# A change to a kernel

A Trainium2 kernel in raw Bass. Each change is traced through the code before it is run; then its result is given, and at the end why.

## The inputs

From the reference program:

~~~python
D_MODEL = 1024
BATCH = 1
SEQ = 256
DEPTH = 2
CTX_LEN = 256
GRID_W = 64
MLA_HEADS = 4
QK_NOPE = 64
QK_ROPE = 32
V_DIM = 64
Q_LORA = 256
KV_LORA = 128
ATTN_W = MLA_HEADS * V_DIM
Q_BLOCK = 128
ROPE_BASE = 10000.0
AXIS_DIM = QK_ROPE // 2
AXIS_FREQS = AXIS_DIM // 2
CONV_W = 256
CONV_K = 31
FOURIER_W = 256
FOURIER_GROUPS = 4
FOURIER_GDIM = FOURIER_W // FOURIER_GROUPS
SGU_W = 256
SGU_GROUPS = 4
SGU_GDIM = SGU_W // SGU_GROUPS
CHUNK = 128
MIX_W = ATTN_W + CONV_W + FOURIER_W + SGU_W
Q_OFF = 0
KV_OFF = Q_OFF + Q_LORA
ROPE_OFF = KV_OFF + KV_LORA
CONV_OFF = ROPE_OFF + QK_ROPE
FOUR_OFF = CONV_OFF + 2 * CONV_W
SGU_OFF = FOUR_OFF + FOURIER_W
GATE_OFF = SGU_OFF + 2 * SGU_W
IN_DIM = GATE_OFF + MIX_W
RMS_EPS = 1e-6
LN_EPS = 1e-5
N_MIX_HEADS = 16
HEAD_DIM = D_MODEL // N_MIX_HEADS
N_HEADS_DIL = 6
DILATED_PAIRS = ((128, 1), (512, 4), (2048, 16))
N_HEADS_DIFF = 4
DIFF_QK_DIM = HEAD_DIM // 2
N_HEADS_SB = 6
D_IN = sum(IN_SIZES)
D_FF = 2816
NORM_EPS = 1e-6
def setup_inputs(seed=0):
    out = dict(first_inputs(seed))
    for name, value in second_inputs(seed + 1).items():
        if name != "x":
            out[name + "_2"] = value
    return out
def setup_inputs(seed=0):
    import zlib
    import numpy as np
    out = dict(_drawn_inputs(seed))
    spreads = {}
    factors = {'ctx': 4.5,
     'b_ada': 3.865,
     'norm_g': 5.325,
     'q_norm_g': 8.0,
     'kv_norm_g': 8.0,
     'conv_b': 8.0,
     'conv_ln_g': 8.0,
     'conv_ln_b': 35.131,
     'b_pw': 25.939,
     'b_fourier': 23.341,
     'sgu_ln_g': 8.0,
     'sgu_ln_b': 8.0,
     'diff_subln_gain_2': 14.577}
    for name, (base, spread) in spreads.items():
        noise = np.random.default_rng([zlib.crc32(name.encode()), seed]).standard_normal(out[name].shape)
        drawn = base * np.exp(spread * noise) if base else spread * noise
        out[name] = __import__('jax').numpy.asarray(drawn.astype(out[name].dtype))
    for name, factor in factors.items():
        out[name] = (out[name] * factor).astype(out[name].dtype)
    return out
~~~

## The kernel

This version passes the check below. Parts that the changes do not touch are left out, as marked.

~~~python
from contextlib import ExitStack
import numpy as np
import concourse.bass as bass
from concourse import mybir
F32 = mybir.dt.float32
F32R = mybir.dt.float32r
ACT = mybir.ActivationFunctionType
ALU = mybir.AluOpType
AXX = mybir.AxisListType.X
P = 128
D = 1024
KD = D // P
T = 256
# ... lines 14 to 24 left out
FG_DIM = 64
ADA_SLOTS = 12
WIN_SLOTS = [(416, 256), (672, 256), (0, 256), (256, 160), (928, 256), (1184, 256), (1440, 256),
# ... lines 28 to 34 stand in the diff
FFN_CHUNKS = FF // P
FFN_SLOTS = 3 * FFN_PAIRS
# ... lines 37 to 42 stand in the diff
        self.sems, self.counts = {}, {}
    def sem(self, stage):
        if stage not in self.sems:
            self.sems[stage] = self.ctx.enter_context(self.nc.semaphore(stage))
        return self.sems[stage]
    def done(self, stage, *key):
        s = self.sem(stage)
        self.counts[stage] = self.counts.get(stage, 0) + 1
        self.table[(stage,) + key] = self.counts[stage]
        return s, 1
    def at(self, stage, *key):
        return self.sem(stage), self.table.get((stage,) + key, 1)
def constants():
# ... lines 56 to 58 left out
    ident = np.eye(P, dtype=f)
# ... lines 60 to 63 left out
    scale = 1.0 / np.sqrt(T * FG_DIM)
# ... lines 65 to 70 left out
    rows = T // 64
# ... lines 72 to 76 left out
    for d in range(ROPE):
        ax, half, fr = d // 16, (d % 16) // 8, d % 8
# ... lines 79 to 111 left out
PB = projection_banks()
# ... lines 113 to 120 left out
YB = [{(t, h): 2 * t + h for t in range(4) for h in range(2)}, {(t, h): 4 + 2 * t + h for t in range(2) for h in range(2)}]
# ... lines 122 to 125 left out
for s, (_, kind, blocks) in enumerate(MIX_SLOTS):
# ... lines 127 to 132 left out
for _, kind, blocks, _ in PROJ2_AHEAD + PROJ2_STEPS:
    PB2.setdefault((kind, blocks[0]), 6 + len(PB2) % 2)
QKSC = [0.125] * 3 + [1.0] * 3 + [32 ** -0.5] * 2 + [1.0] * 2 + [0.125] * 3 + [1.0] * 3
SB_GROUPS = (range(0, 4), range(4, N_SB))
SB_OUT = (2, 3, 0)
UNIT_HEAD = list(range(N_DIL)) + [h for d in range(N_DIFF) for h in (None, N_DIL + d)]
def program(nc, I, out, table):
    ctx = ExitStack()
    with ctx:
        def sb(name, shape, scope=ctx, dt=F32):
            return scope.enter_context(nc.sbuf_tensor(name, shape, dt))
        M = Marks(nc, ctx, table)
        done, at = M.done, M.at
# ... lines 146 to 150 left out
        X = sb("residual", [P, 2, D])
        KB = sb("const_base", [P, C_END])
        vec = sb("vectors", [P, 3, P])
        vT = sb("vectors_T", [P, 3, P])
        ada = sb("ada", [P, 2, 24, 2])
        adag = sb("ada_gain", [P, KD, 2])
        stat = sb("stat", [P, 64])
# ... lines 158 to 160 left out
        pre_row = ytmp[:, :, :].rearrange("p a b -> p (a b)")
        lam_in = sb("lambda_in", [P, 2, 128])
        lamv = sb("lambda", [P, 2, 8])
        first = ctx.enter_context(ExitStack())
# ... lines 165 to 196 left out
        CG = carve(4 * SEGP).rearrange("p (j s n) -> p j s n", j=2, s=2)
# ... lines 198 to 201 left out
        U = carve(1024).rearrange("p (j n) -> p j n", j=2)
# ... lines 203 to 211 left out
        XN2 = sb("x_scaled_2", [P, 2, D])
        HX = sb("input_split", [P, KD, 2, T], dt=F32R)
        HH, HL = HX[:, :, 0, :], HX[:, :, 1, :]
        HBH = sb("hidden_high", [P, 2, T], dt=F32R)
        HBL = sb("hidden_low", [P, 2, T], dt=F32R)
        hbuf = sb("hidden", [P, 2, T])
        sgate = sb("silu_gate", [P, 2, T])
        gsum = sb("gate_sum", [P, 2, T])
# ... lines 220 to 231 left out
        ident, ones = KB[:, C_ID:C_ID + P], KB[:, C_ONES:C_ONES + P]
# ... lines 233 to 239 left out
        B = [ctx.enter_context(nc.psum_tensor(f"bank{i}", [P, 512], F32)) for i in range(8)]
        slot_loaded = [M.sem(f"slot{i}_loaded") for i in range(RING)]
        s_silu, s_h, s_hh, s_hl = (M.sem(n) for n in ("silu_ready", "hidden_ready", "hidden_high_ready", "hidden_low_ready"))
        s_gate, s_up = M.sem("gate_sum_ready"), M.sem("up_sum_ready")
        s_high, s_low, s_used = (M.sem(n) for n in ("unit_high_ready", "unit_low_ready", "unit_used"))
# ... lines 245 to 280 left out
        for kind, n in SITES:
            if kind == "ffn":
                add(("ffn", n), [None] * FFN_SLOTS)
            else:
                w = I["w_in_2"][n]
                two_part.update(len(SLOTS) + s for s, ((b0, b1), _, _) in enumerate(MIX_SLOTS) if b1 != b0 + 1)
                add(("win2", n), [colslot(w, P * b0, 256) if b1 == b0 + 1 else ((colslot(w, P * b0, P)[0], colslot(w, P * b1, P)[0]), P) for (b0, b1), _, _ in MIX_SLOTS])
                add(("wout2", n), [rows2(I["w_out_2"][n], s) for s in range(4)])
        UNITS2, unit_base = [], []
        for kind, n in SITES:
            unit_base.append(len(UNITS2))
            if kind == "ffn":
# ... lines 293 to 299 stand in the diff
        unit_base.append(len(UNITS2))
        last_unit = {m: U for U, (m, _, _) in enumerate(UNITS2)}
# ... lines 302 to 316 left out
        def rows(n):
            return slot(n).rearrange("p (r n) -> p r n", r=2)
        def step(v, j, per):
            return v if j is None else j * per + v
        def y_out(i, t, hf):
            return (s_used, unit_base[i + 1]) if (t, hf) == (1, 1) else at("y_ready", "site", i, t, hf)
        def unit_source(U):
            n, half, kind = UNITS2[U]
# ... lines 325 to 352 left out
        def _(sp):
            def fill(n, src, w):
                if n - RING in last_unit:
                    sp.wait_ge(s_low, last_unit[n - RING] + 1)
                elif n >= RING:
                    sp.wait_ge(*at(*LAST[n - RING]))
                if n in two_part:
                    for q in range(2):
                        sp.dma_start(cols(n)[:, :, q * P:(q + 1) * P], src[q]).then_inc(slot_loaded[n % RING], 16)
                    return
                dst = cols(n, w) if w else rows(n)
                sp.dma_start(dst, src).then_inc(slot_loaded[n % RING], 16)
            sp.dma_start(vec[:, 0, :], I["k_vec1"][0]).then_inc(M.sem("vec_loaded"), 16)
            sp.dma_start(vec[:, 1, :], I["k_vec1"][1]).then_inc(M.sem("vec_loaded"), 16)
            sp.dma_start(vec[:, 2, :], I["k_vec2"]).then_inc(M.sem("vec_loaded"), 16)
            sp.dma_start(KB[:, 0:C_DD], I["k_base"][:, 0:C_DD]).then_inc(M.sem("vec_loaded"), 16)
            n_first = base[("ffn", 0)]
            for n in range(n_first):
                fill(n, *SLOTS[n])
            def ffn(idx):
                g = I["w_ffn_gate_2"][idx // 2, idx % 2].rearrange("(k p) (i n) -> i p k n", p=P, n=256)
                u = I["w_ffn_up_2"][idx // 2, idx % 2].rearrange("(k p) (i n) -> i p k n", p=P, n=256)
                d = I["w_ffn_down_2"][idx // 2, idx % 2].rearrange("(i r p) n -> i p r n", r=2, p=P)
# ... lines 376 to 388 stand in the diff
                else:
                    for s in range(base[("win2", n)], base[("wout2", n)] + 4):
                        fill(s, *SLOTS[s])
            for t in range(2):
                for hf in range(2):
                    sp.wait_ge(*at("x_new", 5, t, hf))
                    cut = slice(hf * 512, (hf + 1) * 512)
                    sp.dma_start(out[0].rearrange("(t p) d -> t p d", p=P)[t][:, cut], X[:, t, cut]).then_inc(M.sem("stored"), 16)
            sp.wait_ge(M.sem("stored"), 64)
        SW = 7 * 16
        @block.gpsimd
        def _(pool):
            def load(dst, src, stage):
                pool.dma_start(dst, src).then_inc(M.sem(stage), 16)
# ... lines 403 to 455 left out
            load(gain_row[:, :], I["final_g"].partition_broadcast(P), "final_loaded")
            small_weights(0)
            layer(0)
# ... lines 459 to 465 stand in the diff
            load(alibi[:, :, :].rearrange("p h n -> p (h n)"), I["k_alibi"], "alibi_loaded")
            for i, (kind, n) in enumerate(SITES):
                if kind == "mix":
                    pool.wait_ge(M.sem("base_loaded"), 48)
                    for h in range(N_SB):
                        pool.wait_ge(*at("softplus_ready", n, h))
                        pool.tensor_tensor(ZP[:, h, :], ZP[:, h, :], full, ALU.mult).then_inc(*done("softplus_masked", n, h))
# ... lines 473 to 479 stand in the diff
        def _(act):
            A = act.activation
            for t in range(2):
                act.dma_start(X[:, t, :], I["x"][0].rearrange("(t p) d -> t p d", p=P)[t]).then_inc(M.sem("x_loaded"), 16)
            for t in range(2):
                act.dma_start(XC[:, t, :], I["ctx"][0].rearrange("(t p) d -> t p d", p=P)[t]).then_inc(M.sem("x_loaded"), 16)
            act.wait_ge(*at("vec_T", 0))
            act.wait_ge(*at("silu_zeroed"))
            A(CS[:, :, 0:2], vT[:, 0, R_C:R_C + 16].rearrange("p (v k) -> p k v", v=2), ACT.Silu).then_inc(*done("silu_c"))
# ... lines 489 to 520 left out
            def layer(L):
# ... lines 522 to 542 left out
                for j in range(2):
# ... lines 544 to 548 left out
                    src = B[PB[L]["a", j]][:, 0:nq].rearrange("p (s n) -> p s n", n=T)
# ... lines 550 to 625 left out
                def weights(i):
                    seg, h, par = UNITS[i] + (i % 2,)
# ... lines 628 to 637 left out
                UNITS = [(seg, h) for seg in range(nq // T) for h in range(HEADS)]
# ... lines 639 to 659 left out
            def high(U, j=None):
                act.wait_ge(*at_slot(UNITS2[U][0], j))
                if U >= SPLIT:
                    act.wait_ge(s_used, step(U - SPLIT + 1, j, 6))
                A(unit_in(WH, U), unit_source(U), ACT.Copy).then_inc(s_high, 1)
            layer(0)
# ... lines 666 to 672 stand in the diff
                    act.wait_ge(*x_half(1, t, hf))
                A(XN2[:, t, :], X[:, t, :], ACT.Square, accum_out=stat[:, t:t + 1]).then_inc(*done("final_squares", t))
                act.wait_ge(*at("final_squares", t))
                A(stat[:, 8 + t:9 + t], stat[:, t:t + 1], ACT.Sqrt, bias=eps[:, 0:1], scale=1.0 / D).then_inc(*done("final_root", t))
            def site_norm(i):
                for t in range(2):
                    for hf in range(2):
                        act.wait_ge(*(at("x_new", i - 1, t, hf) if i else at("final_scaled", t)))
                        A(unread, X[:, t, hf * 512:(hf + 1) * 512], ACT.Square, accum_out=stat[:, 2 * t + hf:2 * t + hf + 1]).then_inc(*done("sum_squares", "site", i, t, hf))
                        if hf == 0:
                            act.wait_ge(*at("sum_squares", "site", i, t, 0))
# ... lines 684 to 692 stand in the diff
                    for hf in range(2):
                        act.wait_ge(*y_out(i, t, hf))
                        A(unread, B[4 + 2 * t + hf][:, :], ACT.Square, accum_out=stat[:, 32 + 2 * t + hf:33 + 2 * t + hf]).then_inc(*done("y_squares", i, t, hf))
                        if hf == 0:
                            act.wait_ge(*at("y_squares", i, t, 0))
                            A(stat[:, 36 + t:37 + t], stat[:, 32 + 2 * t:33 + 2 * t], ACT.Identity, bias=e, scale=by).then_inc(*done("y_squares", i, t, "scaled"))
                    act.wait_ge(*at("y_squares", i, t, 1))
                    A(stat[:, 38 + t:39 + t], stat[:, 33 + 2 * t:34 + 2 * t], ACT.Sqrt, bias=stat[:, 36 + t:37 + t], scale=by).then_inc(*done("y_root", i, t))
            def ffn(i, n):
                f0 = n * FFN_CHUNKS
                def silu(par, ready, free):
                    act.wait_ge(s_gate, ready)
                    if free is not None:
                        act.wait_ge(s_h, free)
                    A(sgate[:, par, :], gsum[:, par, :], ACT.Silu).then_inc(s_silu, 1)
                def hidden_high(par, ready, used, j=None):
                    act.wait_ge(s_h, ready)
                    if used is not None:
                        act.wait_ge(s_used, step(used + 1, j, 6))
                    A(HBH[:, par, :], hbuf[:, par, :], ACT.Copy).then_inc(s_hh, 1)
# ... lines 713 to 715 left out
                hidden_high(0, f0 + 1, None)
                high(a + 7)
                high(a + 8)
                silu(1, f0 + 2, f0 if n else None)
                hidden_high(1, f0 + 2, None)
# ... lines 721 to 727 stand in the diff
                    hidden_high(0, step(f + 1, j, 2), a - 1, j)
                    for U in split[1:4]:
                        high(U, j)
                    silu(1, step(f + 2, j, 2), step(f, j, 2))
# ... lines 732 to 741 stand in the diff
                    if 1 not in tiles:
                        return
                    b = blocks[0]
                    if kind == "qk" and b % 2 == 0:
                        act.wait_ge(s_used, u0 + unit + 1)
                        A(FQ[:, b, :], B[PB2["qk", b]][:, 0:T], ACT.Copy, scale=QKSC[b]).then_inc(*done("qk_ready_act", n, b))
# ... lines 748 to 771 left out
                for group in SB_GROUPS:
# ... lines 773 to 775 left out
                    for h in group:
                        act.wait_ge(*at("z_part", "abs", n, h))
                        A(ZE[:, h, :], ZE[:, h, :], ACT.Exp, scale=-1.0).then_inc(*done("z_part", "exp", n, h))
# ... lines 779 to 793 stand in the diff
                        act.wait_ge(*at("lambda_part", "sums", m))
                        A(lamv[:, m, 2:4], lamv[:, m, 0:2], ACT.Exp).then_inc(*done("lambda_exp", m))
# ... lines 796 to 798 left out
        def _(dve):
            TS, STT, TTn, CP = dve.tensor_scalar, dve.scalar_tensor_tensor, dve.tensor_tensor, dve.tensor_copy
            dve.wait_ge(*at("vec_transposed"))
            CP(vT[:, :, :], B[0][:, 0:384].rearrange("p (b n) -> p b n", b=3)).then_inc(*done("vec_T", 0))
# ... lines 803 to 829 left out
            def layer(L):
# ... lines 831 to 951 left out
                UNITS = [(seg, h) for seg in range(nq // T) for h in range(HEADS)]
                def row_max(i):
                    seg, h, par = UNITS[i] + (i % 2,)
# ... lines 955 to 957 left out
                def row_scale(i):
                    seg, h, par = UNITS[i] + (i % 2,)
# ... lines 960 to 966 left out
                def gated_heads(p):
                    seg, j = UNITS[2 * p][0], UNITS[2 * p][1] // 2
                    src = B[4 + j][:, 0:T] if L == 0 else B[3][:, j * T:(j + 1) * T]
# ... lines 970 to 987 left out
                if L == 0:
                    split_low(23)
                    branch_low(0)
                    branch_low(1)
# ... lines 992 to 998 stand in the diff
                        dve.wait_ge(*at("y_ready", "b1", L, t, hf))
                        dve.wait_ge(*at("gate_row_ready", L, t // 2, hf))
# ... lines 1001 to 1004 left out
                        TTn(ytmp[:, hf, :], B[YB[L][t, hf]][:, :], GB[:, t // 2, hf * 512:(hf + 1) * 512], ALU.mult).then_inc(*done("out_scaled", "b1", L, t, hf))
                        if (t, hf) in ADDED[L]:
                            x = xt(t)[:, hf * 512:(hf + 1) * 512]
                            dve.wait_ge(*at("out_scaled", "b1", L, t, hf))
                            TTn(x, x, ytmp[:, hf, :], ALU.add).then_inc(*done("x_added", L, t, hf))
# ... lines 1010 to 1013 left out
            def conv_steps(L):
                nseg = 2 if L == 0 else 1
                for k in range(CONV_K):
                    for j in range(2):
                        accv = cacc[:, j, 0:nseg * T].rearrange("p (s n) -> p s n", n=T)
                        src = CG[:, j, 0:nseg, k:k + T]
# ... lines 1020 to 1027 left out
            def low(U, j=None):
                dve.wait_ge(s_high, step(U + 1, j, 6))
                TTn(unit_in(WL, U), unit_source(U), unit_in(WH, U).bitcast(F32), ALU.subtract).then_inc(s_low, 1)
# ... lines 1031 to 1038 left out
            def lambdas():
# ... lines 1040 to 1044 left out
                for m in range(2):
                    init = LAM_INIT[m]
                    dve.wait_ge(*at("lambda_exp", m))
                    STT(lamv[:, m, 4:5], lamv[:, m, 3:4], init, lamv[:, m, 2:3], ALU.subtract, ALU.subtract).then_inc(*done("lambda_part", "ready", m))
                    TS(lamv[:, m, 5:6], vT[:, 2, R_SUB + m:R_SUB + m + 1], 1.0 - init, None, ALU.mult).then_inc(*done("lambda_part", "gain", m))
            def site_norm(i):
                if i == 0:
                    dve.wait_ge(*at("final_scaled", 1))
                for t in range(2):
# ... lines 1054 to 1066 stand in the diff
                    dve.wait_ge(M.sem("gain_loaded"), 16 * (i + 1))
                    cut = slice(hf * 512, (hf + 1) * 512)
                    TTn(XN2[:, t, cut], B[4 + 2 * t + hf][:, :], gain_row[:, cut], ALU.mult).then_inc(*done("y_gained", i, t, hf))
                def update(t):
                    dve.wait_ge(*at("y_root", i, t))
                    sc = stat[:, 40 + t:41 + t]
                    dve.reciprocal(sc, stat[:, 38 + t:39 + t]).then_inc(*done("y_scale", i, t))
                    dve.wait_ge(*at("y_scale", i, t))
                    for hf in range(2):
# ... lines 1076 to 1087 stand in the diff
                    dve.wait_ge(s_used, step(used, j, 6))
                    dve.reduce_sum(gsum[:, par, :], B[2 * par][:, :].rearrange("p (h n) -> p n h", h=2), AXX).then_inc(s_gate, 1)
                def product(par, used, ready, j=None):
                    dve.wait_ge(s_used, step(used, j, 6))
                    dve.reduce_sum(hbuf[:, par, :], B[2 * par + 1][:, :].rearrange("p (h n) -> p n h", h=2), AXX).then_inc(s_up, 1)
                    dve.wait_ge(s_up, ready)
                    dve.wait_ge(s_silu, ready)
                    TTn(hbuf[:, par, :], hbuf[:, par, :], sgate[:, par, :], ALU.mult).then_inc(s_h, 1)
                def hidden_low(par, ready):
                    dve.wait_ge(s_hh, ready)
                    TTn(HBL[:, par, :], hbuf[:, par, :], HBH[:, par, :].bitcast(F32), ALU.subtract).then_inc(s_hl, 1)
# ... lines 1099 to 1103 left out
                low(a + 7)
                gate_sum(1, a + 3)
                low(a + 8)
                product(1, a + 4, f0 + 2)
                hidden_low(1, f0 + 2)
# ... lines 1109 to 1115 stand in the diff
                    product(0, a + 2, step(f + 1, j, 2), j)
                    hidden_low(0, step(f + 1, j, 2))
                    for U in split[1:3]:
                        low(U, j)
                    gate_sum(1, a + 4, j)
                    for U in split[3:4]:
                        low(U, j)
                    product(1, a + 5, step(f + 2, j, 2), j)
# ... lines 1124 to 1132 stand in the diff
                    if 1 not in tiles:
                        return
                    b = blocks[0]
                    if kind == "v":
                        dve.wait_ge(s_used, u0 + unit + 2)
                        src = B[PB2["v", b]][:, :].rearrange("p (t b n) -> p t b n", t=2, b=2)
# ... lines 1139 to 1194 left out
                for b in range(2):
# ... lines 1196 to 1199 left out
                    STT(OB2[:, b, :], OB2[:, b, :], lamv[:, n, 5:6], sgate[:, b, :], ALU.mult, ALU.mult).then_inc(*done("o_part", n, "normed", b))
                    dve.wait_ge(*at("o_part", n, "normed", b))
                    split_out(3 + b, OB2[:, b, :], "o_ready")
                for group in SB_GROUPS:
                    for h in group:
                        dve.wait_ge(*at("z_part", "ln", n, h))
                        STT(ZP[:, h, :], B[h % 4][:, 0:384], 0.0, ZE[:, h, :], ALU.max, ALU.add).then_inc(*done("softplus_ready", n, h))
# ... lines 1207 to 1220 stand in the diff
                (ffn if kind == "ffn" else mix)(i, n)
                site_tail(i)
        @block.tensor
        def _(pe):
            mm, tr = pe.matmul, pe.transpose
            readers = {b: [] for b in range(8)}
            def hand_over(b, *reads):
                old, readers[b] = readers[b], list(reads)
                return old
# ... lines 1230 to 1256 left out
            def three(o, lhs, rhs, start, stop):
                for m, (x, y) in enumerate(((0, 0), (0, 1), (1, 0))):
                    last = mm(o, lhs(x), rhs(y), start=start and m == 0, stop=stop and m == 2, skip_group_check=True)
                return last
# ... lines 1261 to 1267 left out
            def layer(L):
# ... lines 1269 to 1302 left out
                def project_split(name, j, u, reader):
                    key = (name,) if j is None else (name, j)
                    bank = PB[0][name if j is None else key]
# ... lines 1306 to 1324 left out
                def project(name, j, n, lhs, out_rows, ncol, reader, first=False):
# ... lines 1326 to 1329 left out
                    bank = PB[L][name if j is None else key]
# ... lines 1331 to 1523 left out
                UNITS = [(seg, h) for seg in range(nq // T) for h in range(HEADS)]
# ... lines 1525 to 1534 left out
                def transposes(i, qt):
                    seg, h = UNITS[i]
                    bank = 2 + qt if L == 0 else 2
# ... lines 1538 to 1543 left out
                def weighted(p):
                    seg, j = UNITS[2 * p][0], UNITS[2 * p][1] // 2
                    k0, nk = (0, 4) if seg == 0 else (2, 2)
                    bank, c = (4 + j, 0) if L == 0 else (3, j * T)
# ... lines 1548 to 1565 left out
                def out_row(s, r):
# ... lines 1567 to 1575 left out
                    for t in range(nt):
                        for hf in range(2):
                            final = s == 3 and r == 1
                            start = s == 0 and r == 0
                            o, tok, half = B[YB[L][t, hf]][:, :], slice(t * P, (t + 1) * P), slice(hf * 512, (hf + 1) * 512)
# ... lines 1581 to 1618 left out
                            out_row(s, r)
                for j in range(2):
                    pe.wait_ge(*at("attn_ready", L, nq // T - 1, j))
# ... lines 1622 to 1672 stand in the diff
                    pe.wait_ge(*at(*r))
                gate_up(0, a, f0 if n else None, None, i)
# ... lines 1675 to 1690 stand in the diff
                    U, b = u0 + unit, blocks[0]
                    if kind == "qk":
                        for r in hand_over(PB2[kind, b], ("qk_ready_act" if b % 2 == 0 else "qk_ready_dve", n, b)):
                            pe.wait_ge(*at(*r))
                        pe.wait_ge(s_low, U + 1)
                        feature_major(B[PB2[kind, b]][:, 0:T], U, i if unit == 0 else None).then_inc(s_used, 1)
                    else:
                        if 0 in tiles:
                            for r in hand_over(PB2[kind, b], ("v2_ready", n, b)):
                                pe.wait_ge(*at(*r))
                        pe.wait_ge(s_low, U + 2)
                        wide = [w[:, U % SPLIT:U % SPLIT + 2, :].rearrange("p u (k n) -> p k u n", k=8) for w in W]
                        for t in tiles:
                            o = B[PB2[kind, b]][:, t * T:(t + 1) * T].rearrange("p (u n) -> p u n", u=2)
                            for k in range(KD):
                                last = three(o, lambda x: H[x][:, k, t * P:(t + 1) * P], lambda y: wide[y][:, k], k == 0, k == KD - 1)
                        if 1 in tiles:
                            last.then_inc(s_used, 2)
# ... lines 1709 to 1721 left out
                def value(h, u):
# ... lines 1723 to 1726 left out
                    src = SS[:, u % 4, :]
# ... lines 1728 to 1760 left out
                    mm(b[:, T:384], FQ[p0:p0 + 64, kb, P:T], FQ[p0:p0 + 64, qb, P:T], start=False, stop=False, skip_group_check=True).then_inc(*done("z_ready", n, h))
                def less_sums(h):
# ... lines 1763 to 1778 stand in the diff
                    pe.wait_ge(*at("ob_part", "square", n, b))
                    for r in hand_over(4 + b, ("ob_part", "root", n, b)):
# ... lines 1781 to 1797 left out
                for h in range(N_SB):
# ... lines 1799 to 1802 left out
                    pe.wait_ge(*at("weight_ready", n, h))
                    pe.wait_ge(*at("v2_ready", n, 5))
# ... lines 1805 to 1812 stand in the diff
                site_norm(i)
                (ffn if kind == "ffn" else mix)(i, n)
INPUTS = ["x", "c", "ctx", "c_ctx", "w_ada", "w_in", "w_uq", "w_ukv", "w_pw", "w_fourier", "sgu_ln_g", "sgu_ln_b", "w_s", "b_s",
          "w_out", "final_g", "norm_gains_2", "w_ffn_gate_2", "w_ffn_up_2", "w_ffn_down_2", "w_in_2", "w_out_2", "diff_lambda_2"]
VECTORS = ["b_ada", "norm_g", "q_norm_g", "kv_norm_g", "conv_w", "conv_b", "conv_ln_g", "conv_ln_b", "b_pw", "b_fourier"]
def kernel(**inputs):
# ... lines 1819 to 1824 left out
    arrays = {n: _np.ascontiguousarray(a[n]) for n in INPUTS if n not in ("c", "c_ctx")}
    banks = []
    for L in range(2):
        rows = [a[n][L].reshape(-1, 128) for n in VECTORS] + [a["c"].reshape(-1, 128), a["c_ctx"].reshape(-1, 128)]
        rows.append(_np.zeros((128 - sum(r.shape[0] for r in rows), 128), _np.float32))
# ... lines 1830 to 1836 stand in the diff
        nc = _bacc.Bacc("TRN2", target_bir_lowering=False, num_devices=1)
        I = {n: nc.dram_tensor("in_" + n, v.shape, _mybir.dt.from_np(v.dtype), kind="ExternalInput").ap() for n, v in arrays.items()}
        out = nc.dram_tensor("out_0", (1, 256, 1024), _mybir.dt.float32, kind="ExternalOutput").ap()
        program(nc, I, out, table)
# ... lines 1841 to 1846 left out
~~~

## The check

Each version is built for the chip and then run in the instruction-level simulator with its race detector on. The run must end, and the outputs must be finite and agree with the reference within bounds. A version can fail by a data race, a semaphore race, a deadlock, NaN or inf, wrong values, a read of memory that it has not written, or a refusal by the build. The simulator fills memory that was never written with NaN and refuses most reads of bytes that still belong to an earlier tile. The race detector takes semaphore waits and drains, with what follows from them, as order. Queue order serves between TensorE's matmuls and transposes, except in the row-tile case below; on another engine it does not order a compute instruction's write after an earlier compute instruction's read, whatever the distance. It also counts as data races, when nothing orders them, two engines on one PSUM bank and 32-partition quadrant, reads included; two matmuls from different row tiles of one tiling mode into one bank and quadrant; and two Pool instructions in which different Q7 cores both read or both write the same 16 partitions, the cores being counted from each operand's start partition. A wait on an engine's compute instruction covers its earlier compute instructions. Most reads of SBUF or PSUM bytes last written under another tensor's name are refused, padding included.

## Change 1, to the kernel above

~~~diff
--- before.py
+++ after.py
@@ -28,7 +28,7 @@
              (1696, 256), (1952, 256), (2208, 256), (2464, 256)]
 WOUT_ORDER = ((1, 2, 3, 0), (1, 2, 3, 0))
 R_BADA, R_NORM, R_QN, R_KVN, R_CW, R_CB, R_CLG, R_CLB, R_BPW, R_BF, R_C = 0, 24, 32, 34, 35, 97, 99, 101, 103, 105, 107
-R_SUB = 0
+R_SUB, R_PRE = 0, 2
 N_DIL, N_DIFF, N_SB = 6, 4, 6
 FF = 2816
 FFN_PAIRS = FF // (2 * P)
@@ -37,6 +37,8 @@
 NEG = -1.0e30
 RING = 3
 SPLIT = 6
+EARLY = 2
+WARM = 4
 class Marks:
     def __init__(self, nc, ctx, table):
         self.nc, self.ctx, self.table = nc, ctx, table
@@ -293,7 +295,9 @@
                 b0 = base[("ffn", n)]
                 for q in range(FFN_PAIRS):
                     m = b0 + 3 * q
-                    UNITS2 += [(m, 0, "c"), (m + 1, 0, "c")] + ([(m - 1, 1, "r")] if q else []) + [(m, 1, "c"), (m + 1, 1, "c"), (m + 2, 0, "r")]
+                    back = [(m - 1, 1, "r")] if q else []
+                    late = q == FFN_PAIRS - 1
+                    UNITS2 += [(m, 0, "c"), (m + 1, 0, "c")] + ([] if late else back) + [(m, 1, "c"), (m + 1, 1, "c")] + (back if late else []) + [(m + 2, 0, "r")]
                 UNITS2.append((b0 + FFN_SLOTS - 1, 1, "r"))
             else:
                 UNITS2 += [(base[("win2", n)] + q // 2, q % 2, "c") for q in range(24)] + [(base[("wout2", n)] + q // 2, q % 2, "r") for q in range(8)]
@@ -376,13 +380,15 @@
                 b0 = base[("ffn", idx)]
                 for q, src in enumerate((g, u, d)):
                     fill(b0 + q, src[0], 0 if q == 2 else 256)
-                with sp.Fori(0, FFN_PAIRS - 1) as j:
+                with sp.Fori(0, FFN_PAIRS - 2) as j:
                     for q, src in enumerate((g, u, d)):
                         n = b0 + 3 + q
                         sp.wait_ge(s_low, j * 6 + (last_unit[n - RING] + 1))
                         s = src[bass.ds(j + 1, 1)]
                         dst = cols(n) if q < 2 else rows(n)
                         sp.dma_start(dst, s.rearrange("i p a n -> p (i a) n")).then_inc(slot_loaded[n % RING], 16)
+                for q, src in enumerate((g, u, d)):
+                    fill(b0 + 3 * (FFN_PAIRS - 1) + q, src[FFN_PAIRS - 1], 0 if q == 2 else 256)
             for kind, n in SITES:
                 if kind == "ffn":
                     ffn(n)
@@ -459,7 +465,7 @@
             layer(1)
             pool.wait_ge(*at("x_added", 1, 1, 1))
             pool.wait_ge(*at("x_updated", "b1", 1, 1, 0))
-            load(pre_row, I["norm_gains_2"][0, 0].partition_broadcast(P), "pre_loaded")
+            load(pre_row[:, 512:D], I["norm_gains_2"][0, 0, 512:D].partition_broadcast(P), "pre_loaded")
             pool.wait_ge(*at("final_scaled", 1))
             load(gain_row[:, :], I["norm_gains_2"][0, 1].partition_broadcast(P), "gain_loaded")
             pool.wait_ge(*at("attn", 1, 0, 1))
@@ -473,7 +479,7 @@
                 if i < 5:
                     nxt = i + 1
                     pool.wait_ge(*at("x_scaled", "site", i, 1, 1))
-                    load(pre_row, I["norm_gains_2"][nxt // 3, 2 * (nxt % 3)].partition_broadcast(P), "pre_loaded")
+                    load(pre_row[:, 512:D], I["norm_gains_2"][nxt // 3, 2 * (nxt % 3), 512:D].partition_broadcast(P), "pre_loaded")
                     pool.wait_ge(*at("y_gained", i, 1, 1))
                     load(gain_row[:, :], I["norm_gains_2"][nxt // 3, 2 * (nxt % 3) + 1].partition_broadcast(P), "gain_loaded")
         @block.scalar
@@ -666,7 +672,7 @@
             layer(1)
             A(stat[:, 60:61], eps[:, 0:1], ACT.Sqrt)
             act.wait_ge(*at("attn", 1, 0, 1))
-            for unit in range(3):
+            for unit in range(EARLY):
                 high(unit)
             for t in range(2):
                 for hf in range(2):
@@ -684,9 +690,12 @@
                             A(stat[:, 4 + t:5 + t], stat[:, 2 * t:2 * t + 1], ACT.Identity, bias=eps[:, 0:1], scale=1.0 / D).then_inc(*done("sum_squares", "site", i, t, "scaled"))
                     act.wait_ge(*at("sum_squares", "site", i, t, 1))
                     A(stat[:, 8 + t:9 + t], stat[:, 2 * t + 1:2 * t + 2], ACT.Sqrt, bias=stat[:, 4 + t:5 + t], scale=1.0 / D).then_inc(*done("rms_ready", "site", i, t))
-                for b in range(4):
-                    act.wait_ge(*at("x_T", "site", i, b))
-                    A(HH[:, 2 * b:2 * b + 2, :], B[b][:, :].rearrange("p (q n) -> p q n", q=2), ACT.Copy).then_inc(*done("input_high", i, b))
+                for c in range(4):
+                    act.wait_ge(*(at("x_T", "site", i, c) if c < 2 else at("input_ready", i, c - 2)))
+                    A(HH[:, c, :], B[4 + c % 2][:, c // 2 * T:(c // 2 + 1) * T], ACT.Copy, scale=vT[:, 2, R_PRE + 8 * i + c:R_PRE + 8 * i + c + 1]).then_inc(*done("input_high", i, c))
+                for c in (4, 6):
+                    act.wait_ge(*at("x_T", "site", i, c))
+                    A(HH[:, c:c + 2, :], B[c // 2][:, :].rearrange("p (q n) -> p q n", q=2), ACT.Copy).then_inc(*done("input_high", i, c))
             def site_tail(i):
                 for t in range(2):
                     e, by = (eps[:, 3:4], 4.0 / D) if SITES[i][0] == "ffn" else (eps[:, 0:1], 1.0 / D)
@@ -721,7 +730,7 @@
                 high(a + 9)
                 high(a + 10)
                 def pair(a, f, j=None):
-                    split = [U for U in range(a + 6, a + 12) if U < min(len(UNITS2), unit_base[i + 1] + 3)]
+                    split = list(range(a + 6, a + 12))
                     for U in split[0:1]:
                         high(U, j)
                     silu(0, step(f + 1, j, 2), step(f - 1, j, 2))
@@ -732,10 +741,18 @@
                     hidden_high(1, step(f + 2, j, 2), a + 2, j)
                     for U in split[4:]:
                         high(U, j)
-                with act.Fori(0, FFN_PAIRS - 2) as j:
+                with act.Fori(0, FFN_PAIRS - 3) as j:
                     pair(a + 5, f0 + 2, j)
-                pair(a + 5 + 6 * (FFN_PAIRS - 2), f0 + FFN_CHUNKS - 2)
+                pair(a + 5 + 6 * (FFN_PAIRS - 3), f0 + FFN_CHUNKS - 4)
+                a, f = a + 5 + 6 * (FFN_PAIRS - 2), f0 + FFN_CHUNKS - 2
+                high(a + 6)
+                silu(0, f + 1, f - 1)
+                hidden_high(0, f + 1, a - 1)
+                for U in range(a + 7, min(len(UNITS2), a + 7 + EARLY)):
+                    high(U)
+                silu(1, f + 2, f)
                 A(stat[:, 60:61], eps[:, 0:1], ACT.Sqrt)
+                hidden_high(1, f + 2, a + 4)
             def mix(i, n):
                 u0 = unit_base[i]
                 def projected(unit, kind, blocks, tiles):
@@ -779,15 +796,18 @@
                     for h in group:
                         act.wait_ge(*at("z_part", "exp", n, h))
                         A(ZE[:, h, :], ZE[:, h, :], ACT.Ln, bias=1.0).then_inc(*done("z_part", "ln", n, h))
+                    if group == SB_GROUPS[0]:
+                        high(u0 + 30)
+                        high(u0 + 31)
                 for h in range(N_SB):
                     act.wait_ge(*at("log_weight", n, h))
                     A(ZP[:, h, :], ZE[:, h, :], ACT.Exp).then_inc(*done("weight_ready", n, h))
                 A(stat[:, 60:61], eps[:, 0:1], ACT.Sqrt)
-                for U in range(u0 + 24, u0 + 29):
-                    high(U + SPLIT)
+                for U in range(u0 + 32, u0 + 32 + EARLY):
+                    high(U)
             for i, (kind, n) in enumerate(SITES):
                 site_norm(i)
-                for unit in range(3, SPLIT):
+                for unit in range(EARLY, SPLIT):
                     high(unit_base[i] + unit)
                 if i == 1:
                     for m in range(2):
@@ -992,7 +1012,7 @@
                     for u in range(24, 30):
                         split_low(u)
                 if L:
-                    for unit in range(3):
+                    for unit in range(EARLY):
                         low(unit)
                 for t in range(nt):
                     for hf in range(2):
@@ -1054,13 +1074,17 @@
                     dve.wait_ge(*at("rms_ready", "site", i, t))
                     dve.reciprocal(stat[:, 12 + t:13 + t], stat[:, 8 + t:9 + t]).then_inc(*done("inverse", "rms", "site", i, t))
                     dve.wait_ge(*at("inverse", "rms", "site", i, t))
+                    cut = slice(0, 512)
+                    TS(XN2[:, t, cut], X[:, t, cut], stat[:, 12 + t:13 + t], None, ALU.mult).then_inc(*done("x_scaled", "site", i, t, 0))
                     dve.wait_ge(M.sem("pre_loaded"), 16 * (i + 1))
-                    for hf in range(2):
-                        cut = slice(hf * 512, (hf + 1) * 512)
-                        STT(XN2[:, t, cut], X[:, t, cut], stat[:, 12 + t:13 + t], pre_row[:, cut], ALU.mult, ALU.mult).then_inc(*done("x_scaled", "site", i, t, hf))
-                for b in range(4):
-                    dve.wait_ge(*at("input_high", i, b))
-                    TTn(HL[:, 2 * b:2 * b + 2, :], B[b][:, :].rearrange("p (q n) -> p q n", q=2), HH[:, 2 * b:2 * b + 2, :].bitcast(F32), ALU.subtract).then_inc(*done("input_ready", i, b))
+                    cut = slice(512, D)
+                    STT(XN2[:, t, cut], X[:, t, cut], stat[:, 12 + t:13 + t], pre_row[:, cut], ALU.mult, ALU.mult).then_inc(*done("x_scaled", "site", i, t, 1))
+                for c in range(4):
+                    dve.wait_ge(*at("input_high", i, c))
+                    STT(HL[:, c, :], B[4 + c % 2][:, c // 2 * T:(c // 2 + 1) * T], vT[:, 2, R_PRE + 8 * i + c:R_PRE + 8 * i + c + 1], HH[:, c, :].bitcast(F32), ALU.mult, ALU.subtract).then_inc(*done("input_ready", i, c))
+                for c in (4, 6):
+                    dve.wait_ge(*at("input_high", i, c))
+                    TTn(HL[:, c:c + 2, :], B[c // 2][:, :].rearrange("p (q n) -> p q n", q=2), HH[:, c:c + 2, :].bitcast(F32), ALU.subtract).then_inc(*done("input_ready", i, c))
             def site_tail(i):
                 def gained(t, hf):
                     dve.wait_ge(*at("y_squares", i, t, hf))
@@ -1076,12 +1100,10 @@
                         cut = slice(hf * 512, (hf + 1) * 512)
                         dve.wait_ge(*at("y_gained", i, t, hf))
                         STT(X[:, t, cut], XN2[:, t, cut], sc, X[:, t, cut], ALU.mult, ALU.add).then_inc(*done("x_new", i, t, hf))
-                gained(0, 0)
-                gained(0, 1)
-                gained(1, 0)
-                update(0)
-                gained(1, 1)
-                update(1)
+                for t in range(2):
+                    gained(t, 0)
+                    gained(t, 1)
+                    update(t)
             def ffn(i, n):
                 f0 = n * FFN_CHUNKS
                 def gate_sum(par, used, j=None):
@@ -1109,7 +1131,7 @@
                 low(a + 9)
                 low(a + 10)
                 def pair(a, f, j=None):
-                    split = [U for U in range(a + 6, a + 12) if U < min(len(UNITS2), unit_base[i + 1] + 3)]
+                    split = list(range(a + 6, a + 12))
                     gate_sum(0, a + 1, j)
                     for U in split[0:1]:
                         low(U, j)
@@ -1124,9 +1146,19 @@
                     hidden_low(1, step(f + 2, j, 2))
                     for U in split[4:]:
                         low(U, j)
-                with dve.Fori(0, FFN_PAIRS - 2) as j:
+                with dve.Fori(0, FFN_PAIRS - 3) as j:
                     pair(a + 5, f0 + 2, j)
-                pair(a + 5 + 6 * (FFN_PAIRS - 2), f0 + FFN_CHUNKS - 2)
+                pair(a + 5 + 6 * (FFN_PAIRS - 3), f0 + FFN_CHUNKS - 4)
+                a, f = a + 5 + 6 * (FFN_PAIRS - 2), f0 + FFN_CHUNKS - 2
+                gate_sum(0, a + 1)
+                low(a + 6)
+                product(0, a + 2, f + 1)
+                hidden_low(0, f + 1)
+                gate_sum(1, a + 3)
+                for U in range(a + 7, min(len(UNITS2), a + 7 + EARLY)):
+                    low(U)
+                product(1, a + 4, f + 2)
+                hidden_low(1, f + 2)
             def mix(i, n):
                 u0 = unit_base[i]
                 def projected(unit, kind, blocks, tiles):
@@ -1207,14 +1239,17 @@
                     for h in group:
                         dve.wait_ge(*at("z_less_sum", n, h))
                         STT(ZE[:, h, :], B[h % 4][:, 0:384], 0.0, gap, ALU.min, ALU.add).then_inc(*done("log_weight", n, h))
+                    if group == SB_GROUPS[0]:
+                        low(u0 + 30)
+                        low(u0 + 31)
                 for b in range(3):
                     dve.wait_ge(*at("attn3", n, 2 * b + 1))
                     split_out(5 + b, B[SB_OUT[b]][:, 0:T], "o_ready")
-                for U in range(u0 + 24, u0 + 29):
-                    low(U + SPLIT)
+                    if b:
+                        low(u0 + 31 + b)
             for i, (kind, n) in enumerate(SITES):
                 site_norm(i)
-                for unit in range(3, SPLIT):
+                for unit in range(EARLY, SPLIT):
                     low(unit_base[i] + unit)
                 if i == 1:
                     lambdas()
@@ -1622,51 +1657,56 @@
                 for r in range(2):
                     out_row(3, r)
             def site_norm(i):
+                for r in hand_over(0):
+                    pe.wait_ge(*at(*r))
+                for _ in range(WARM if i else 3 * WARM):
+                    mm(B[0][:, :], ident, KB[:, 0:512], start=True, stop=True)
                 for t in range(2):
-                    for b in range(4):
-                        pe.wait_ge(*at("x_scaled", "site", i, t, b // 2))
-                        if t == 0:
-                            for r in hand_over(b, ("input_ready", i, b)):
+                    for c in (0, 2, 1, 3, 4, 5, 6, 7):
+                        pe.wait_ge(*at("x_scaled", "site", i, t, c // 4))
+                        bank, half = (4 + c % 2, c // 2) if c < 4 else (c // 2, c % 2)
+                        if t == 0 and half == 0:
+                            for r in hand_over(bank, ("input_ready", i, c + 2 if c < 4 else c)):
                                 pe.wait_ge(*at(*r))
-                        for q in range(2):
-                            c = 2 * b + q
-                            last = tr(B[b][:, q * T + t * P:q * T + (t + 1) * P], XN2[:, t, c * P:(c + 1) * P], ident)
-                        if t:
-                            last.then_inc(*done("x_T", "site", i, b))
+                        last = tr(B[bank][:, half * T + t * P:half * T + (t + 1) * P], XN2[:, t, c * P:(c + 1) * P], ident)
+                        if t and half:
+                            last.then_inc(*done("x_T", "site", i, c - 2 if c < 4 else c - 1))
+            def input_part(i, k):
+                if k < 4 or k % 2 == 0:
+                    pe.wait_ge(*at("input_ready", i, k))
             W, H, HB = (WH, WL), (HH, HL), (HBH, HBL)
             def feature_major(o, U, site=None):
                 for k in range(KD):
-                    if site is not None and k % 2 == 0:
-                        pe.wait_ge(*at("input_ready", site, k // 2))
+                    if site is not None:
+                        input_part(site, k)
                     last = three(o, lambda x: unit_in(W[x], U)[:, k, :], lambda y: H[y][:, k, :], k == 0, k == KD - 1)
                 return last
             def wide_product(b, U, site):
                 for k in range(KD):
-                    if site is not None and k % 2 == 0:
-                        pe.wait_ge(*at("input_ready", site, k // 2))
+                    if site is not None:
+                        input_part(site, k)
                     mm(b[:, :].rearrange("p (h n) -> p h n", h=2), unit_in(WH, U)[:, k, :], HX[:, k, :, :], start=(k == 0), stop=False, skip_group_check=True)
                     last = mm(b[:, 0:T], unit_in(WL, U)[:, k, :], HH[:, k, :], start=False, stop=(k == KD - 1), skip_group_check=True)
                 return last
             def ffn(i, n):
                 f0 = n * FFN_CHUNKS
-                for t in range(2):
-                    for hf in range(2):
-                        for r in hand_over(4 + 2 * t + hf, ("x_new", i, t, hf)):
-                            pe.wait_ge(*at(*r))
                 def gate_up(par, U, free, j=None, site=None):
                     if free is not None:
                         pe.wait_ge(s_h, free)
                     for q in range(2):
                         pe.wait_ge(s_low, step(U + q + 1, j, 6))
                         wide_product(B[2 * par + q], U + q, site if q == 0 else None).then_inc(s_used, 1)
-                def down(par, U, ready, first, final, j=None):
+                def down_row(par, U, t, first, final):
+                    for hf in range(2):
+                        last = three(B[4 + 2 * t + hf][:, :], lambda x: HB[x][:, par, t * P:(t + 1) * P], lambda y: W[y][:, U % SPLIT, hf * 512:(hf + 1) * 512], first, final)
+                        if final and (t, hf) != (1, 1):
+                            last.then_inc(*done("y_ready", "site", i, t, hf))
+                    return last
+                def down(par, U, ready, first, j=None):
                     pe.wait_ge(s_hl, ready)
                     pe.wait_ge(s_low, step(U + 1, j, 6))
                     for t in range(2):
-                        for hf in range(2):
-                            last = three(B[4 + 2 * t + hf][:, :], lambda x: HB[x][:, par, t * P:(t + 1) * P], lambda y: W[y][:, U % SPLIT, hf * 512:(hf + 1) * 512], first, final)
-                            if final and (t, hf) != (1, 1):
-                                last.then_inc(*done("y_ready", "site", i, t, hf))
+                        last = down_row(par, U, t, first, False)
                     last.then_inc(s_used, 1)
                 a = unit_base[i]
                 for r in hand_over(0) + hand_over(1):
@@ -1675,16 +1715,30 @@
                 for r in hand_over(2) + hand_over(3):
                     pe.wait_ge(*at(*r))
                 gate_up(1, a + 2, f0 if n else None)
-                down(0, a + 4, f0 + 1, True, False)
+                for t in range(2):
+                    for hf in range(2):
+                        for r in hand_over(4 + 2 * t + hf, ("x_new", i, t, hf)):
+                            pe.wait_ge(*at(*r))
+                down(0, a + 4, f0 + 1, True)
                 def pair(a, f, j=None):
                     gate_up(0, a, step(f - 1, j, 2), j)
-                    down(1, a + 2, step(f, j, 2), False, False, j)
+                    down(1, a + 2, step(f, j, 2), False, j)
                     gate_up(1, a + 3, step(f, j, 2), j)
-                    down(0, a + 5, step(f + 1, j, 2), False, False, j)
-                with pe.Fori(0, FFN_PAIRS - 2) as j:
+                    down(0, a + 5, step(f + 1, j, 2), False, j)
+                with pe.Fori(0, FFN_PAIRS - 3) as j:
                     pair(a + 5, f0 + 2, j)
-                pair(a + 5 + 6 * (FFN_PAIRS - 2), f0 + FFN_CHUNKS - 2)
-                down(1, a + 6 * FFN_PAIRS - 1, f0 + FFN_CHUNKS, False, True)
+                pair(a + 5 + 6 * (FFN_PAIRS - 3), f0 + FFN_CHUNKS - 4)
+                a, f = a + 5 + 6 * (FFN_PAIRS - 2), f0 + FFN_CHUNKS - 2
+                gate_up(0, a, f - 1)
+                gate_up(1, a + 2, f)
+                down(1, a + 4, f, False)
+                for t in range(2):
+                    for par in range(2):
+                        pe.wait_ge(s_hl, f + 1 + par)
+                        pe.wait_ge(s_low, a + 6 + par)
+                        last = down_row(par, a + 5 + par, t, False, par == 1)
+                        if t:
+                            last.then_inc(s_used, 1)
             def mix(i, n):
                 u0 = unit_base[i]
                 def product(unit, kind, blocks, tiles):
@@ -1763,16 +1817,17 @@
                     pe.wait_ge(*at("softplus_masked", n, h))
                     mm(B[h % 4][:, 0:384], ntri, ZP[:, h, :], start=False, stop=False, skip_group_check=True)
                     mm(B[h % 4][:, P:T], negones, ZP[:, h, T:384], start=False, stop=True, skip_group_check=True).then_inc(*done("z_less_sum", n, h))
-                def out_rows(k):
+                def out_rows(k, tiles=(0, 1)):
                     U = u0 + 24 + k
                     pe.wait_ge(s_low, U + 1)
                     pe.wait_ge(*at("o_ready", n, k))
-                    for t in range(2):
+                    for t in tiles:
                         for hf in range(2):
                             last = three(B[4 + 2 * t + hf][:, :], lambda x: H[x][:, k, t * P:(t + 1) * P], lambda y: W[y][:, U % SPLIT, hf * 512:(hf + 1) * 512], k == 0, k == KD - 1)
                             if k == KD - 1 and (t, hf) != (1, 1):
                                 last.then_inc(*done("y_ready", "site", i, t, hf))
-                    last.then_inc(s_used, 1)
+                    if 1 in tiles:
+                        last.then_inc(s_used, 1)
                 for h in SB_GROUPS[0]:
                     z(h)
                 for b in range(2):
@@ -1805,8 +1860,10 @@
                     hv = N_DIL + N_DIFF + h
                     mm(o[:, 0:T], FV[:, 0, hv * 64:(hv + 1) * 64], ZP[:, h, 0:T], start=True, stop=False, skip_group_check=True)
                     mm(o[:, P:T], FV[:, 1, hv * 64:(hv + 1) * 64], ZP[:, h, T:384], start=False, stop=True, skip_group_check=True).then_inc(*done("attn3", n, h))
-                for k in range(5, KD):
-                    out_rows(k)
+                out_rows(5)
+                for t in range(2):
+                    out_rows(6, (t,))
+                    out_rows(7, (t,))
             layer(0)
             layer(1)
             for i, (kind, n) in enumerate(SITES):
@@ -1830,7 +1887,8 @@
         banks.append(_np.concatenate(rows))
     arrays["k_vec1"] = _np.stack(banks)
     rows = [_np.concatenate([a["diff_subln_gain_2"][m]] * 2)[None] for m in range(2)]
-    rows.append(_np.zeros((128 - 2, 128), _np.float32))
+    rows += [a["norm_gains_2"][l, 2 * q].reshape(-1, 128) for l in range(2) for q in range(3)]
+    rows.append(_np.zeros((128 - 50, 128), _np.float32))
     arrays["k_vec2"] = _np.concatenate(rows)
     arrays.update(constants())
     def build(table):
~~~

### Trace

1. Hunks in order.
- `R_PRE = 2`, `EARLY = 2`, `WARM = 4` are new.
- UNITS2 of the last FFN pair puts the previous down unit behind the four gate/up units.
- The SP loop loses a trip and gains three static `fill` calls.
- `pre_row` loads only columns 512:1024 (two places).
- ACT: early units go from 3 to 2; `input_high` is cut into c = 0..3 (banks 4, 5, with a vT scale) and c = 4, 6 (banks 2, 3); the FFN tail is written out; mix highs move.
- DVE: the same splits, plus a new order in `site_tail`.
- PE: warm matmuls on bank 0, transposes on banks 4, 5, 2, 3, `input_part`, `down_row`, `out_rows` by tile.
- Host: 48 gain rows in `k_vec2`.

2. Unit numbers, from the site's base. FFN_PAIRS = 2816/256 = 11. Pair 0 has 5 units, pair q starts at 5+6(q-1), and pair 10 starts at 59. Its order is 59 gate0, 60 up0, 61 gate1, 62 up1, 63 the half-1 down of pair 9, 64 down half 0, and then 65 down half 1. The total is 66. The Fori now has 8 trips: j=0 is pair 1 and splits 11..16, j=7 is pair 8 and splits 53..58. The static pair 9 splits 59..64. The reordered pair is never addressed through j, so the constant stride of 6 holds.

3. SP fills. The Fori of 9 trips fills pairs 1..9, waiting `last_unit` of pair 0 (2, 3, 7) plus 1 plus 6j. Pair 10 uses `fill`, whose `last_unit` values are 56, 57 and, for the moved down unit, 63. The old constant would have given 61, but the static call takes 63. The fill of down 10 waits `s_low` 64. Does that block unit 63? No: unit 63 reads down 9, and only 64 and 65 need down 10. ACT's `high(64)` comes after `high(63)`, and DVE's `low(63)` needs only the latter. No cycle.

4. FFN tail, a=59, f=f0+20. PE runs units 59, 60 (`s_h` f-1), 61, 62 (`s_h` f), 63 (`s_hl` f), then four `down_row` calls. `s_used` reaches 64 after unit 63, then 65 and 66 in t=1. `y_out` for (1,1) waits `unit_base[i+1]` = 66, which is met only by the final row. Both rows of t=0 precede t=1, and `y_ready` is raised only at par 1. Bank sums are complete then.

5. ACT tail: `high(65)` waits used 60; `hidden_high(0, f+1, a-1)` waits used 59, so down unit 58 has read HBH[0]. `high(66)` and `high(67)` wait used 61 and 62, both reachable before hidden 1. `hidden_high(1, f+2, a+4)` waits used 64, so unit 63 has read HBH[1]. Slots for 66 and 67 wait `s_low` 62 and, at most, 63, both raised in pair 9. No cycle.

6. DVE tail: `product(1, a+4, f+2)` writes hbuf[1] after used 63 only, and unit 63 (the one that waited `s_hl` f) counts as 64. Is the write ordered after `hidden_low(1, f)`'s read of hbuf[1]? PE no longer orders it. But `product(0, ..., f+1)` does `dve.wait_ge(s_up, ready)` on a DVE reduce that was issued after that hidden_low, and a wait on an engine's compute instruction covers its earlier compute instructions. The reordered PE thus leaves another closing line. sgate[1] is guarded by `s_h` f, and gsum[1] by the earlier `s_silu` f. Banks 2 and 3 are free by `s_h` f.

7. Input banks. PE order is c = 0, 2, 1, 3, 4..7. Marks are raised at t=1 with half=1: c=2 gives key 0, c=3 key 1, c=5 key 4, c=7 key 6. ACT waits exactly 0, 1, 4, 6. A bank conflict between ACT c=2 and DVE c=0 on bank 4? ACT waits `input_ready` 0. ACT c=3 on bank 5 waits `input_ready` 1. ACT c=1 is on bank 5 while DVE c=0 is on bank 4. ACT c=4 is on bank 2 while DVE is on 5. The two never share a bank unordered. Reader keys 2, 3, 4, 6 are the last reads of their banks, since DVE waits on the ACT read first.

8. Bank handovers. FFN now takes banks 4..7 after two `gate_up` calls, still before `down(0, ...)`, which is their first FFN write. Banks 4 and 5 return `input_ready` 2 and 3; 6 and 7 return the earlier y readers. In the mix, unit 0 waits all `input_ready` keys (0..3, 4, 6 through `input_part`), so banks 2..5 are free for anything later.

9. Warm matmuls write bank 0 without waiting for `x_scaled`. Who read bank 0 last? After an FFN, `gate_sum(0)` for f+1, and PE has waited `s_hl` f+1 before `down_row`. After a mix, the last `SB_OUT` bank is 0, read by `split_out(7)`, and PE waited `o_ready` 7 in `out_rows(7)`. At site 0 `hand_over(0)` returns the layer's recorded readers; those lines are left out. Operands `ident` and `KB[:, 0:512]` are both fp32 and in SBUF, and the output is 512 fp32, one bank. SP loads `0:C_DD` and other lines load the rest; the value of C_DD is left out. Nothing printed shows columns below 512 unwritten.

10. Scale values. `k_vec2` has 2+48+78 = 128 rows; site i = 3l+q takes row 2+8i+c, which is channels 128c.., matching a transposed chunk's partitions. vT[:, 2] is copied whole from bank 0 at the start. Chunks 0..3 skip pre_row in XN2 and get the gain once; chunks 4..7 get it from pre_row[512:]. No double or missing gain. ACT takes a [128,1] scale per the Trainium skill's ScalarE page. DVE's STT has one PSUM tensor and one SBUF tensor, which is legal.

11. XN2 is now written before `pre_loaded`. The earlier DVE read in `update` is covered: `rms_ready` follows ACT's wait on `x_new`. Site 0 is covered by `final_scaled`. In `site_tail`, `update(0)` needs only `y_root` 0, which ACT produces before touching t=1. HH writes wait `x_T`, which follows all PE reads of the old HH.

12. Mix. The old tail made 30..34 and the new code makes 30, 31, then 32, 33; the next site makes 2..5 of its own, so all units occur once on both engines in the same order. `high(u0+30)` and `high(u0+31)` wait used 25 and 26, which are `out_rows(0)` and `out_rows(1)`. Would PE need ACT's group 1 before them? o_ready 3 and 4 come before the DVE groups, so inputs are early; the PE position is in left-out lines. DVE `low(u0+31+b)` gives 32, 33 after `split_out` 6 and 7, with used 27 and 28 raised by k=2, 3, ahead of `out_rows(5)`. `out_rows(6)` and `(7)` increment once each, at tile 1, reaching 32 after 31.

13. Weighing: the riskiest printed access is the hbuf[1] write in the tail, closed by `dve.wait_ge(s_up, ready)` in `product(0)`. The bank sharing of ACT and DVE on 4 and 5 is closed by `input_ready` c-2. What remains open lies in unprinted lines: the place of the first `out_rows` (a possible deadlock) and the coverage of KB below column 512. The forecast is a pass.

Verdict before the run: it passes the check (chance of passing: 77 in 100).

### Result

The version passed the check. It also gave the right result on a Trainium2 chip.

## Why change 1 passed

A near version failed with a data race:

~~~text
PsumBankConflict: PSUM bank conflict (core 0): Activation READ(bank4) and the earlier PE WRITE(bank4) both use PSUM bank 4, partitions 0-31, and nothing orders them: the earlier instruction is PE instruction #1612 and engine Activation is only synchronized with PE instructions through #1610.
Prior Instruction I-7044 :  PE Matmult wait:S[x_scaled]>=11 out=[dt.float32@bank4_set+384:[[512, 128], [1, 128]]] in=[dt.float32@const_base_set:[[3272, 128], [1, 128]], dt.float32@x_scaled_2_set+1280:[[2048, 128], [1, 128]]] start_tensor_calc=True stop_tensor_calc=True is_transpose=True tile_size=(128, 128) tile_position=(0, 0)  update:S[x_T]++1
[cut]
~~~

From that version to this one:

~~~diff
--- before.py
+++ after.py
@@ -692,7 +692,5 @@
                     A(stat[:, 8 + t:9 + t], stat[:, 2 * t + 1:2 * t + 2], ACT.Sqrt, bias=stat[:, 4 + t:5 + t], scale=1.0 / D).then_inc(*done("rms_ready", "site", i, t))
                 for c in range(4):
-                    act.wait_ge(*at("x_T", "site", i, c))
-                    if c >= 2:
-                        act.wait_ge(*at("input_ready", i, c - 2))
+                    act.wait_ge(*(at("x_T", "site", i, c) if c < 2 else at("input_ready", i, c - 2)))
                     A(HH[:, c, :], B[4 + c % 2][:, c // 2 * T:(c // 2 + 1) * T], ACT.Copy, scale=vT[:, 2, R_PRE + 8 * i + c:R_PRE + 8 * i + c + 1]).then_inc(*done("input_high", i, c))
                 for c in (4, 6):
@@ -1665,5 +1663,5 @@
                     mm(B[0][:, :], ident, KB[:, 0:512], start=True, stop=True)
                 for t in range(2):
-                    for c in range(KD):
+                    for c in (0, 2, 1, 3, 4, 5, 6, 7):
                         pe.wait_ge(*at("x_scaled", "site", i, t, c // 4))
                         bank, half = (4 + c % 2, c // 2) if c < 4 else (c // 2, c % 2)
@@ -1672,8 +1670,6 @@
                                 pe.wait_ge(*at(*r))
                         last = tr(B[bank][:, half * T + t * P:half * T + (t + 1) * P], XN2[:, t, c * P:(c + 1) * P], ident)
-                        if t and c in (0, 1, 2, 3):
-                            last.then_inc(*done("x_T", "site", i, c))
-                        if t and c in (5, 7):
-                            last.then_inc(*done("x_T", "site", i, c - 1))
+                        if t and half:
+                            last.then_inc(*done("x_T", "site", i, c - 2 if c < 4 else c - 1))
             def input_part(i, k):
                 if k < 4 or k % 2 == 0:
~~~

The riskiest place is banks 4 and 5 in `site_norm`, where each bank now holds two feature chunks (c and c+2) that ACT and DVE read one at a time. PE orders the transposes `for c in (0, 2, 1, 3, 4, 5, 6, 7)` and raises `x_T` only under `if t and half`. Key 0 is therefore raised by chunk 2, the last write to bank 4, and key 1 by chunk 3, the last write to bank 5. ACT's first read of each bank waits for that mark, so no transpose into the bank is left. For c = 2, 3 ACT waits `input_ready` c-2, which puts its read after DVE's read of the same bank; DVE in turn waits `input_high`.

The near version went through `range(KD)` and marked chunks 0..3 singly. The message shows it: ACT's READ of bank4 is synchronized with PE only through #1610, while #1612 writes `bank4_set+384` from `x_scaled_2_set+1280`. Offset 1280 is t=1, column 256, chunk 2; 384 is half 1, t=1. #1610 is thus likely chunk 0, two transposes earlier. Different columns did not help: the rule, in the check and the Trainium skill's PSUM page, goes by bank and 32-partition quadrant.

The trace in hindsight. Step 7 decided it: marks on the second half of each bank, and `input_ready` c-2 between DVE and ACT.

The unit numbers of step 12 hold: `range(u0 + 24, u0 + 29)` plus SPLIT makes 30..34 from the site's base, and the new code makes 30, 31, then 32, 33. 

Steps 9 and 12 rested on left-out lines: site 0's readers of bank 0, KB below column 512, and where the first `out_rows` stand. The pass settles these for the simulator, and the correct chip run agrees.

To carry over. When a change packs separately consumed chunks into one PSUM bank, check that the first reader on another engine waits for the last write to the whole bank and quadrant, not just for its own columns, or that the later writes wait for that reader, and that the two reading engines are ordered on it.
